# A change to a kernel

A Trainium2 kernel in Tile. Each change is traced through the code before it is run; then its result is given, and at the end why.

## The inputs

From the reference program:

~~~python
D_MODEL = 1024
BATCH = 1
SEQ = 1024
DEPTH = 1
GRID_W = 64
CTX_LEN = 256
D_MIX = D_MODEL
SSD_WIDTH = D_MIX // 2
SSD_HEADDIM = 64
SSD_HEADS = SSD_WIDTH // SSD_HEADDIM
SSD_GROUPS = 2
HEADS_PER_GROUP = SSD_HEADS // SSD_GROUPS
SSD_STATE = 128
SSD_CONV = 3
SSD_CHUNK = 128
XBC_WIDTH = SSD_WIDTH + 2 * SSD_GROUPS * SSD_STATE
FNET_WIDTH = D_MIX // 4
FNET_GROUPS = 4
FNET_GDIM = FNET_WIDTH // FNET_GROUPS
POOL_WINDOWS = (2, 4, 8, 16)
POOL_WIDTH = D_MIX // 4
POOL_GDIM = POOL_WIDTH // len(POOL_WINDOWS)
D_FF = 256 * ((8 * D_MODEL // 3 + 255) // 256)
FFN_CONV = 3
OFF_Z = 0
OFF_XBC = OFF_Z + SSD_WIDTH
OFF_DT = OFF_XBC + XBC_WIDTH
OFF_FNET = OFF_DT + 2 * SSD_HEADS
OFF_POOL = OFF_FNET + FNET_WIDTH
N_IN = OFF_POOL + POOL_WIDTH
ALPHA = (2.0 * DEPTH) ** 0.25
BETA = (8.0 * DEPTH) ** -0.25
EPS = 1e-6
kernel_name = "hybrid_ssd_fourier_pool_convffn_prefix"
~~~

The reference program's inputs, by name, type and shape:

~~~text
x: float32 [1, 1024, 1024]
c: float32 [1, 1024]
ctx: float32 [1, 256, 1024]
c_ctx: float32 [1024]
w_ada: float32 [1, 1024, 6144]
b_ada: float32 [1, 6144]
w_in: float32 [1, 1024, 2064]
ssd_conv_w: float32 [1, 3, 1024]
ssd_conv_b: float32 [1, 1024]
ssd_dt_bias: float32 [1, 2, 8]
ssd_a_log: float32 [1, 2, 8]
ssd_d: float32 [1, 8]
ssd_norm_w: float32 [1, 512]
fnet_w: float32 [1, 4, 64, 64]
pool_w: float32 [1, 4, 64, 64]
pool_scale: float32 [1, 256]
w_out: float32 [1, 1024, 1024]
ln1_g: float32 [1, 1024]
ln1_b: float32 [1, 1024]
ffn_w_up: float32 [1, 1024, 5632]
ffn_conv_w: float32 [1, 3, 3, 5632]
ffn_conv_b: float32 [1, 5632]
ffn_w_down: float32 [1, 2816, 1024]
ln2_g: float32 [1, 1024]
ln2_b: float32 [1, 1024]
~~~

## The kernel

This version passes the check below. Parts that the changes do not touch are left out, as marked.

~~~python
import math
from contextlib import ExitStack
import concourse.bass as bass
import concourse.tile as tile
from concourse import mybir
from concourse._compat import with_exitstack
F32 = mybir.dt.float32
F32R = mybir.dt.float32r
AF = mybir.ActivationFunctionType
ALU = mybir.AluOpType
PSUM = bass.MemoryType.PSUM
P = 128
D = 1024
T = 1024
NT = T // P
KD = D // P
NCTX = 256
DFF = 2816
NPAIR = DFF // P
ALPHA = 2.0 ** 0.25
EPS = 1e-6
def rev_ap(t, hi, n):
    a = t[:, hi : hi + 1]
    return bass.AP(a.tensor, a.offset, [list(a.ap[0]), [-1, n]])
@with_exitstack
# ... lines 26 to 30 left out
):
    nc = tc.nc
    V, S, G, TE = nc.vector, nc.scalar, nc.gpsimd, nc.tensor
    dbg = dbg or {}
    def dump(name, ap):
        if name in dbg:
            nc.sync.dma_start(dbg[name], ap)
    x, ctx_in = x[0], ctx_in[0]
    w_ada, b_ada, w_in, w_out = w_ada[0], b_ada, w_in[0], w_out[0]
    w_up, w_down = ffn_w_up[0], ffn_w_down[0]
    cp = ctx.enter_context(tc.tile_pool(name="cp", bufs=1))
    hp = ctx.enter_context(tc.tile_pool(name="hp", bufs=1))
    ps = ctx.enter_context(tc.tile_pool(name="ps", bufs=1, space=PSUM))
    sm = ctx.enter_context(tc.tile_pool(name="sm", bufs=2))
    qp = ctx.enter_context(tc.tile_pool(name="qp", bufs=1))
    slx = ExitStack()
    sl = slx.enter_context(tc.tile_pool(name="sl", bufs=1))
    def psa(name):
        return ps.tile([P, 1024], F32, tag="A", name=name, bufs=3)
    def psb(name):
        return ps.tile([P, 512], F32, tag="B", name=name, bufs=2)
    def qt(tag, name, shape=(P, 1024), dt=F32):
        return qp.tile(list(shape), dt, tag=tag, name=name)
    rings = {"raw": ("wr0", "wr1"), "W": ("W0", "W1"), "EM": ("EM0", "EM1"), "wp": ("w0", "w1")}
    turn = {}
    def ring(key, name, shape=(P, 1024), dt=F32):
        i = turn[key] = turn.get(key, -1) + 1
        return qt(rings[key][i % len(rings[key])], name, shape, dt)
    def half(tag, name, shape=(P, 512), dt=F32):
        return sl.tile(list(shape), dt, tag=tag, name=name, bufs=2)
    mat = cp.tile([P, 4, P], F32, name="mat")
    nc.sync.dma_start(mat, k_mat)
    ident, tri_f, tri_b, ones = mat[:, 0, :], mat[:, 1, :], mat[:, 2, :], mat[:, 3, :]
    prow = qt("q15", "prow", [P, P])
    V.memset(prow, 0.0)
    r0 = 0
    for src in (c, c_ctx, ssd_conv_w, ssd_conv_b, ssd_norm_w, pool_scale, b_ada[:, 0:2048]):
        v = src
        while len(v.shape) > 1 and v.shape[0] == 1:
            v = v[0]
        v = v.rearrange("t (r q) -> (t r) q", q=P) if len(v.shape) == 2 else v.rearrange("(r q) -> r q", q=P)
        n = v.shape[0]
        nc.sync.dma_start(prow[r0 : r0 + n, :], v)
        r0 += n
    tp = psb("prow_t")
    TE.transpose(tp[:, :P], prow, ident)
    col = cp.tile([P, 70], F32, name="col")
    V.tensor_copy(col, tp[:, :70])
    V.tensor_scalar(col[:, 62:70], col[:, 62:70], 1.0, None, op0=ALU.add)
    sil = cp.tile([P, KD, 32], F32, tag="sil", name="sil")
# ... lines 81 to 83 left out
    def cw(tap, tl):
        return col[:, 16 + tap * 8 + tl : 17 + tap * 8 + tl]
    def cb(tl):
        return col[:, 40 + tl : 41 + tl]
    def htile(tag, name):
        return hp.tile([P, KD, 512], F32R, tag=tag, name=name)
    def newton(r, v, n, name):
        t = sm.tile([P, n], F32, tag=f"rt{n}", name=f"{name}_t")
        V.tensor_tensor(t, r, r, op=ALU.mult)
        V.tensor_tensor(t, t, v, op=ALU.mult)
        V.tensor_scalar(t, t, -0.5, 1.5, op0=ALU.mult, op1=ALU.add)
        q = sm.tile([P, n], F32, tag=f"rq{n}", name=f"{name}_q")
        V.tensor_tensor(q, r, t, op=ALU.mult)
        return q
    def rstd(var, n, name, scale=1.0):
        v = sm.tile([P, n], F32, tag=f"rv{n}", name=f"{name}_v")
        V.tensor_scalar(v, var, scale, EPS, op0=ALU.mult, op1=ALU.add)
        s = sm.tile([P, n], F32, tag=f"rs{n}", name=f"{name}_s")
        S.activation(s, v, AF.Sqrt)
        r = sm.tile([P, n], F32, tag=f"rr{n}", name=f"{name}_r")
        V.reciprocal(r, s)
        return newton(r, v, n, name)
    def ln_stats(srcs, name):
        n = len(srcs)
        mv = sm.tile([P, n, 2], F32, tag=f"bmv{n}", name=f"{name}_mv")
        for i, src in enumerate(srcs):
            st = sm.tile([P, 2, 6], F32, tag="bst", name=f"{name}_st{i}")
            for j in range(2):
                V.bn_stats(st[:, j, :], src[:, j * 512 : (j + 1) * 512])
            V.bn_aggr(mv[:, i, :], st)
        r = rstd(mv[:, :, 1], n, name)
        nmr = sm.tile([P, n], F32, tag=f"nmr{n}", name=f"{name}_nmr")
        V.scalar_tensor_tensor(nmr, mv[:, :, 0], -1.0, r, op0=ALU.mult, op1=ALU.mult)
        return mv[:, :, 0], r, nmr
    def mod_transpose(xns, c0, name):
        n = len(xns)
        w, kk = n * P, 8 // n
        pt = psa(name)
        for k in range(kk):
            for i, xn in enumerate(xns):
                TE.transpose(pt[:, k * w + i * P : k * w + i * P + P], xn[:, (c0 + k) * P : (c0 + k + 1) * P], ident)
        return pt
    def mod_split(pt, n, c0, sc, sh, hi, lo, tmps, lo_eng):
        w, kk = n * P, 8 // n
        per = 512 // w
        for h in range(2):
            k0 = c0 + h * per
            tmp = tmps()
            a = hi(k0, k0 + per)
            for k in range(per):
                src = pt[:, (h * per + k) * w : (h * per + k + 1) * w]
                S.activation(a[:, k, :], src, AF.Identity, bias=sh(k0 + k), scale=sc(k0 + k))
                V.tensor_scalar(tmp[:, k * w : k * w + w], src, sc(k0 + k), sh(k0 + k), op0=ALU.mult, op1=ALU.add)
            lo_eng().tensor_tensor(lo(k0, k0 + per), tmp[:, 0:512].rearrange("p (k n) -> p k n", n=w), a.bitcast(F32),
                                   op=ALU.subtract)
    def cycle(*items):
        st = [-1]
        def nxt():
            st[0] += 1
            return items[st[0] % len(items)]
        return nxt
    def split(raw, hi, lo, eng=None):
        S.activation(hi, raw, AF.Identity)
        (eng or G).tensor_tensor(lo, raw, hi.bitcast(F32), op=ALU.subtract)
    ZW = 264
    def wraw(name):
        return ring("raw", name, [P, 4, ZW])
    wtags = cycle(("wh0", "wl0"), ("wh1", "wl1"))
    def wblock(c0, name, tags=None):
        raw = wraw(f"{name}_r")
        rv = raw[:].rearrange("p a b -> p (a b)")[:, 0:1024].rearrange("p (k n) -> p k n", n=P)
        nc.sync.dma_start(rv, w_in[:, c0 : c0 + P].rearrange("(k p) n -> p k n", p=P))
        th, tl = tags or wtags()
        wh, wl = qt(th, f"{name}_h", [P, KD, P], F32R), qt(tl, f"{name}_l", [P, KD, P], F32R)
        split(rv, wh[:], wl[:])
        return wh, wl
    def zload(j, q):
        raw = wraw(f"zb{j}{q}_r")
        rows = w_in[q * 512 : (q + 1) * 512, :].rearrange("(k p) n -> p k n", p=P)
        if j == 0:
            nc.sync.dma_start(raw[:, :, 0:16], rows[:, :, 1536:1552])
            nc.sync.dma_start(raw[:, :, 16:ZW], rows[:, :, 0:248])
        else:
            nc.sync.dma_start(raw, rows[:, :, 248:512])
        return raw
    def zsplit(j, q, raw, tags):
        wh, wl = qt(tags[0], f"zb{j}{q}_h", [P, 4, ZW], F32R), qt(tags[1], f"zb{j}{q}_l", [P, 4, ZW], F32R)
        split(raw[:], wh[:], wl[:])
        return wh, wl
    xr = {}
    def load_x(t):
        xr[t] = qt(f"q{t}", f"xr{t}")
        nc.sync.dma_start(xr[t], x[t * P : (t + 1) * P, :])
    wa = {}
    watag = cycle(*(f"q{i}" for i in range(8, 14)))
    def load_wa(hf, kk):
        wa[hf, kk] = qt(watag(), f"wa{hf}{kk}", [P, 2, 512])
        src = w_ada[kk * P : (kk + 1) * P, 0:2048].rearrange("p (s n) -> p s n", s=2)
        nc.sync.dma_start(wa[hf, kk], src[:, :, hf * 512 : hf * 512 + 512])
    zb = {}
    for t in range(4):
        load_x(t)
    zr = [zload(0, q) for q in range(2)]
    for kk in range(KD):
        load_wa(0, kk)
    for q in range(2):
        zb[0, q] = zsplit(0, q, zr[q], wtags())
    for kk in range(KD):
        load_wa(1, kk)
    for t in range(4, 8):
        load_x(t)
    zr = [zload(1, q) for q in range(2)]
    for q in range(2):
        zb[1, q] = zsplit(1, q, zr[q], (f"X{2 * q}", f"X{2 * q + 1}"))
    ctxr = [qt(f"q{14 + a}", f"ctxr{a}") for a in range(2)]
    for a in range(2):
        nc.sync.dma_start(ctxr[a], ctx_in[a * P : (a + 1) * P, :])
    hh = [htile("H0", "hh0"), htile("H1", "hh1")]
    hl = [htile("H2", "hl0"), htile("H3", "hl1")]
    ada1 = sl.tile([P, 2, 8, 2], F32, name="ada1")
    def ada_half(hf):
        pm = psb(f"pm{hf}")
        for kk in range(KD):
            for s in range(2):
                TE.matmul(pm[32 * s : 32 * s + 32, :], sil[:, kk, :], wa[hf, kk][:, s, :], start=kk == 0,
                          stop=kk == KD - 1)
        arow = half("xw", f"arow{hf}")
        V.tensor_copy(arow[0:64, :], pm[0:64, :])
        pcol = psb(f"pcol{hf}")
        for q in range(4):
            TE.transpose(pcol[:, q * 64 : q * 64 + 64], arow[0:64, q * P : q * P + P], ident[0:64, 0:64])
        f = slice(hf * 4, hf * 4 + 4)
        pcv = pcol[:, 0:256].rearrange("p (q s j) -> p s q j", s=2, j=32)
        bias = col[:, 54:70].rearrange("p (s f) -> p s f", s=2)[:, :, f]
        V.tensor_tensor(ada1[:, :, f, :], pcv[:, :, :, 0:2], bias.unsqueeze(3).broadcast_to([P, 2, 4, 2]), op=ALU.add)
    tmps = cycle(lambda: half("xw", "ht"), lambda: half("bc", "ht"))
    def latents(gi, c0s):
        for c0 in c0s:
            pt = mod_transpose([xr[4 * gi + i] for i in range(4)], c0, f"h{gi}_{c0}")
            mod_split(pt, 4, c0, lambda k: ada1[:, 1, k, 0:1], lambda k: ada1[:, 0, k, 0:1],
                      lambda a, b: hh[gi][:, a:b, :], lambda a, b: hl[gi][:, a:b, :], lambda: tmps()(),
                      cycle(G, V, G))
    def norm(dst, src, mu, r, nmr, i, eng):
        if eng is S:
            S.activation(dst, src, AF.Identity, bias=nmr[:, i : i + 1], scale=r[:, i : i + 1])
        else:
            eng.tensor_scalar(dst, src, mu[:, i : i + 1], r[:, i : i + 1], op0=ALU.subtract, op1=ALU.mult)
    st = ln_stats([xr[t] for t in range(4)], "ln1_0")
    for i in range(4):
        norm(xr[i], xr[i], *st, i, V)
    def d3(name):
        return sl.tile([P, 10, 16], F32, name=name)
    dtr = sl.tile([P, 10, 16], F32, tag="dtr", name="dtr")
    zs = nc.dram_tensor("z_scratch", [T, 512], F32, kind="Internal").ap()
    def dt_perm(ap):
        return ap.rearrange("p (d g h) -> p d g h", d=2, g=2)
    def dt_out(tl):
        return dtr[:, tl, :].rearrange("p (g d h) -> p d g h", d=2, g=2)
    def zmm(pt, j, t, k, first, last):
        wh, wl = zb[j, k // 4]
        ah = hh[t // 4][:, k, (t % 4) * P : (t % 4 + 1) * P]
        al = hl[t // 4][:, k, (t % 4) * P : (t % 4 + 1) * P]
        for i, (a, b) in enumerate(((ah, wh), (ah, wl), (al, wh))):
            TE.matmul(pt[:, j * 512 : j * 512 + ZW], a, b[:, k % 4, :], start=first and i == 0, stop=last and i == 2)
    def z_out(t, pt):
        V.tensor_copy(dt_out(t), dt_perm(pt[:, 0:16]))
        zst = ring("EM", f"zst{t}", [P, 512])
        S.activation(zst[:, 0:248], pt[:, 16:ZW], AF.Silu)
        S.activation(zst[:, 248:512], pt[:, 512 : 512 + ZW], AF.Silu)
        nc.sync.dma_start(zs[t * P : (t + 1) * P, :], zst)
    ada_half(0)
    latents(0, (0, 2))
    ada_half(1)
    latents(0, (4, 6))
    st = ln_stats([xr[t] for t in range(4, 8)], "ln1_1")
    for i in range(4):
        norm(xr[4 + i], xr[4 + i], *st, i, S if i % 2 else V)
    for t in range(4):
        pt = psa(f"pz{t}")
        for j in range(2):
            for k in range(KD):
                zmm(pt, j, t, k, k == 0, k == KD - 1)
        z_out(t, pt)
    latents(1, (0, 2, 4, 6))
    hch = [qt(f"q{8 + i}", f"hch{i}", [P, 4, NCTX], F32R) for i in range(2)]
    hcl = [qt(f"q{10 + i}", f"hcl{i}", [P, 4, NCTX], F32R) for i in range(2)]
    st = ln_stats([ctxr[0], ctxr[1]], "ln1_2")
    for i in range(2):
        norm(ctxr[i], ctxr[i], *st, i, S if i % 2 else V)
    adar = nc.dram_tensor("ada_scratch", [32, P], F32, kind="Internal").ap()
    aacc = {}
    ptags = [("W0", "W1", "q1", "q2", "q3")[i % 5] for i in range(10)]
    ptags += [("W0", "W1", "X0", "X1", "X2", "X3")[i % 6] for i in range(22)]
    def ada_piece(i):
        j, kk, q = i // 16, (i % 16) // 2, i % 2
        o = 2048 + j * 2048 + q * 1024
        if i % 16 < 2:
# ... lines 281 to 283 left out
        t = qt(ptags[i], f"wad{i}")
        nc.sync.dma_start(t, w_ada[kk * P : (kk + 1) * P, o : o + 1024])
        av = aacc[j, q][:]
        if i % 2:
            S.activation(t, t, AF.Identity, scale=sil[:, kk, 0:1])
            G.tensor_tensor(av, av, t, op=ALU.add)
        else:
            V.scalar_tensor_tensor(av, t, sil[:, kk, 0:1], av, op0=ALU.mult, op1=ALU.add)
    def ada_rows(j):
        pt = psb(f"pada{j}")
        arw = half("xw", f"arw{j}")
        for b in range(4):
            TE.matmul(pt[32 * b : 32 * b + 32, :], ones[:, 0:32], aacc[j, b // 2][:, (b % 2) * 512 : (b % 2) * 512 + 512],
                      start=True, stop=True)
        S.copy(arw, pt)
        for b in range(4):
            nc.sync.dma_start(adar[j * 16 + b * 4 : j * 16 + b * 4 + 4, :].rearrange("(o a) b -> o (a b)", o=1),
                              arw[32 * b : 32 * b + 1, :])
    npiece = [0]
    def pieces(n):
        for _ in range(n):
            if npiece[0] < 32:
                ada_piece(npiece[0])
                npiece[0] += 1
    for t in range(4, 8):
        pt = psa(f"pz{t}")
        for j in range(2):
            for k in range(KD):
                zmm(pt, j, t, k, k == 0, k == KD - 1)
        z_out(t, pt)
        pieces(2)
    wnext = wblock(512 + 4 * P, "wx4", ("q12", "q13"))
    for c0 in (0, 4):
        pt = mod_transpose(ctxr, c0, f"hc_{c0}")
        mod_split(pt, 2, c0, lambda k: ada1[:, 1, k, 1:2], lambda k: ada1[:, 0, k, 1:2],
                  lambda a, b: hch[a // 4][:, a % 4 : a % 4 + b - a, :], lambda a, b: hcl[a // 4][:, a % 4 : a % 4 + b - a, :],
                  lambda: tmps()(), cycle(G, V))
    def proj_feat(w, pt, mids=()):
        mids = list(mids)
        wh, wl = w
        for k in range(KD):
            for i, (a, b) in enumerate(((wh, hh), (wh, hl), (wl, hh))):
                for q in range(2):
                    TE.matmul(pt[:, q * 512 : q * 512 + 512], a[:, k, :], b[q][:, k, :],
                              start=k == 0 and i == 0, stop=k == KD - 1 and i == 2)
            if k % 2 == 1 and mids:
                for f in mids.pop(0):
                    f()
    def proj_ctx(whk, wlk, pt):
        i = 0
        for k in range(KD):
            ch_, cl_ = hch[k // 4][:, k % 4, :], hcl[k // 4][:, k % 4, :]
            for a, b in ((whk(k), ch_), (whk(k), cl_), (wlk(k), ch_)):
                TE.matmul(pt[:, 0:NCTX], a, b, start=i == 0, stop=i == 23)
                i += 1
    def dt_ctx():
        pt = psb("pdtc")
        proj_ctx(lambda k: zb[0, k // 4][0][:, k % 4, 0:P], lambda k: zb[0, k // 4][1][:, k % 4, 0:P], pt)
        dct = half("xw", "dct", [P, NCTX])
        V.tensor_copy(dct[0:16, :], pt[0:16, 0:NCTX])
        return dct
    par = sl.tile([P, 40], F32, name="par")
    nc.sync.dma_start(par[:, 0:16], ssd_dt_bias[0].rearrange("d h -> (d h)").partition_broadcast(P))
    nc.sync.dma_start(par[:, 16:32], ssd_a_log[0].rearrange("d h -> (d h)").partition_broadcast(P))
    nc.sync.dma_start(par[:, 32:40], ssd_d[0].partition_broadcast(P))
    dcol = par[:, 32:40]
    pe = sl.tile([P, 2, 17], F32, name="pe")
    nc.sync.dma_start(pe, k_pool)
    parp = sl.tile([P, 32], F32, name="parp")
# ... lines 353 to 355 left out
    def b10(ap):
        return ap.unsqueeze(1).broadcast_to([P, 10, 16])
    dtv, etot, ecs, ncs = (d3(n) for n in ("dtv", "etot", "ecs", "ncs"))
    nea = sl.tile([P, 16], F32, name="nea")
    wdec = sl.tile([P, 10, 16], F32, name="wdec")
    scr = nc.dram_tensor("cs_scratch", [P, P], F32, kind="Internal").ap()
    dts = {}
    def dsel(ap, d):
        return ap.rearrange("p (t d h) -> p t d h", d=2, h=4)[:, :, d, :]
    def dv(t, tl, d):
        return t[:, tl, :].rearrange("p (g d h) -> p g d h", g=2, d=2)[:, :, d, :]
    def decay_a(dct):
        for j in range(2):
            pt = psb(f"pdct{j}")
            TE.transpose(pt[:, 0:16], dct[0:16, j * P : (j + 1) * P], ident[0:16, 0:16])
            V.tensor_copy(dt_out(8 + j), dt_perm(pt[:, 0:16]))
        dtmp = qt("q15", "dtmp", [P, 6, 10, 16])
        dt1, dt2, dt3, dA, cs, tot = (dtmp[:, i] for i in range(6))
        V.tensor_tensor(dtr, dtr, b10(parp[:, 0:16]), op=ALU.add)
        V.tensor_scalar(dt1, dtr, -1.0, None, op0=ALU.mult)
        V.tensor_tensor(dt1, dt1, dtr, op=ALU.min)
        S.activation(dt1, dt1, AF.Exp)
        S.activation(nea, parp[:, 16:32], AF.Exp)
        V.tensor_scalar(dt2, dt1, 2.0, None, op0=ALU.add)
        V.reciprocal(dt3, dt2)
        V.tensor_tensor(dt1, dt1, dt3, op=ALU.mult)
        V.tensor_tensor(dt2, dt1, dt1, op=ALU.mult)
# ... lines 383 to 385 left out
        V.scalar_tensor_tensor(dt3, dt3, 1.0, dt1, op0=ALU.add, op1=ALU.mult)
        V.tensor_scalar(dtr, dtr, 0.0, None, op0=ALU.max)
        V.scalar_tensor_tensor(dtv, dt3, 2.0, dtr, op0=ALU.mult, op1=ALU.add)
# ... lines 389 to 391 left out
    def decay_b():
        dAf = dts["dA"].rearrange("p t n -> p (t n)")
        cs, tot = dts["cs"], dts["tot"]
        pt = psb("pcs")
        TE.matmul(pt[:, 0:160], tri_f, dAf, start=True, stop=True)
        TE.matmul(pt[:, 160:320], tri_b, dAf, start=True, stop=True)
# ... lines 398 to 405 left out
        V.tensor_tensor(wdec, tot, cs, op=ALU.subtract)
        S.activation(wdec, wdec, AF.Exp)
        V.tensor_tensor(wdec, wdec, dtv, op=ALU.mult)
        V.tensor_tensor(dv(wdec, 8, 0), dv(wdec, 8, 0), dv(etot, 9, 0), op=ALU.mult)
        V.tensor_tensor(dv(wdec, 9, 1), dv(wdec, 9, 1), dv(etot, 8, 1), op=ALU.mult)
    def decay_c():
        csf = dts["cs"].rearrange("p t n -> p (t n)")
        pt = psb("pcsT")
        TE.transpose(pt[:, 0:P], csf[:, 0:128], ident)
        csT = half("xw", "csT", [P, P])
        V.tensor_copy(csT, pt[:, 0:P])
        nc.sync.dma_start(scr, csT)
    blocks = [("B", 4), ("C", 6), ("B", 5), ("C", 7), ("x", 0), ("x", 1), ("x", 2), ("x", 3)]
    bT, cT, btok, xtok = [None] * 2, [None] * 2, [None] * 2, [None] * 4
    btc = sl.tile([P, 2, 256], F32, name="btc")
    xtc = [None]
    def xch(ch):
        return xtok[ch // 2][:, ch % 2, :]
    def conv1d(pt, n, tl, acc):
        S.activation(acc[:, 0:n], pt[:, 0:n], AF.Identity, bias=cb(tl), scale=cw(1, tl))
        V.scalar_tensor_tensor(acc[:, 1:n], pt[:, 0 : n - 1], cw(0, tl), acc[:, 1:n], op0=ALU.mult, op1=ALU.add)
        V.scalar_tensor_tensor(acc[:, 0 : n - 1], pt[:, 1:n], cw(2, tl), acc[:, 0 : n - 1], op0=ALU.mult, op1=ALU.add)
        S.activation(acc[:, 0:n], acc[:, 0:n], AF.Silu)
    def block_a(bi, w, mids):
        kind, tl = blocks[bi]
        pt = psa(f"px{tl}")
        proj_feat(w, pt, mids)
        if kind == "B":
            dst = bT[tl - 4] = qt(f"q{tl - 4}", f"bT{tl}")
        elif kind == "C":
            dst = cT[tl - 6] = qt(f"q{tl - 4}", f"cT{tl}")
        else:
            dst = qt(f"q{6 + tl % 2}", f"cv{tl}")
        acc = None
# ... lines 440 to 469 left out
    ms = nc.dram_tensor("m_scratch", [NT, P, 1024], F32, kind="Internal").ap()
    def chunk_pre(ch, g):
# ... lines 472 to 475 left out
        E, U = eu[:, 0], eu[:, 1]
        gt = sl.tile([P, 2, P], F32, tag="gt", name=f"gt{ch}{g}")
# ... lines 478 to 493 left out
        G.tensor_tensor(U, U, E, op=ALU.mult)
# ... lines 495 to 497 left out
    def pre(n):
        return [lambda a=pres.pop(0): chunk_pre(*a) for _ in range(min(n, len(pres)))]
    dct = [None]
    def dtc():
        dct[0] = dt_ctx()
# ... lines 503 to 516 left out
    ss = nc.dram_tensor("s_scratch", [NT, P, 2, 512], F32, kind="Internal").ap()
    def xweight(eng, src, tl, d, name):
        xw = half("xw", name, [P, 2, 256])
        eng.tensor_tensor(xw[:].rearrange("p g (h q) -> p g h q", q=64),
                          src.rearrange("p (g h q) -> p g h q", g=2, q=64),
                          dv(wdec, tl, d).unsqueeze(3).broadcast_to([P, 2, 4, 64]), op=ALU.mult)
        return xw
    stag = [cycle("q6", "q7"), cycle("q12", "q13")]
    state = [None, None]
    def init_state(d):
        pt = psb(f"pinit{d}")
        xw = [xweight(V if j else G, xtc[0][:, j, :], 8 + j, d, f"xwc{d}{j}") for j in range(2)]
        for g in range(2):
            for j in range(2):
                TE.matmul(pt[:, g * 256 : g * 256 + 256], btc[:, j, g * P : g * P + P], xw[j][:, g, :],
                          start=j == 0, stop=j == 1)
        state[d] = qt(stag[d](), f"st{d}_0", [P, 2, 256])
        S.copy(state[d], pt[:].rearrange("p (g n) -> p g n", g=2))
        nc.sync.dma_start(ss[7 * d][:, d, :], state[d][:].rearrange("p g n -> p (g n)"))
# ... lines 536 to 538 left out
        pt = psb(f"pst{d}_{ch}")
        for g in range(2):
            TE.matmul(pt[:, g * 256 : g * 256 + 256], btok[g][:, ch, :], xw[:, g, :], start=True, stop=True)
        dst, src = qt(stag[d](), f"st{d}_{n + 1}", [P, 2, 256]), state[d]
# ... lines 543 to 548 left out
    def steps(n):
        return [lambda: state_step(n, 0), lambda: state_step(n, 1)]
    PQW = [None]
    def four_weights():
        pq = qt("q15", "PQW", [P, 768])
        G.memset(pq, 0.0)
        PQ = pq[:, 0:512].rearrange("p (j q n) -> p j q n", j=2, q=2)
# ... lines 556 to 560 left out
        pt = psb("pPQ")
# ... lines 562 to 565 left out
        for j in range(2):
            for g in range(2):
                r = slice(g * 64, g * 64 + 64)
                V.tensor_copy(PQ[r, j, :, r], pt[r, j * 128 : j * 128 + 128].rearrange("p (q d) -> p q d", q=2))
        for gi in range(4):
            r = slice((gi % 2) * 64, (gi % 2) * 64 + 64)
            nc.sync.dma_start(pw[r, gi // 2, r], pool_w[0, gi])
        PQW[0] = (PQ, pw)
    def four_fold(j, f, tag):
# ... lines 575 to 583 left out
        ex = sm.tile([P, 4], F32, tag="fex", name=f"fex{j}")
# ... lines 585 to 589 left out
    def four_chan(j, feo, ex):
        PQ = PQW[0][0]
        ftt = qt("q6", f"ft{j}")
        ft = ftt[:].rearrange("p (n q d) -> p n q d", q=2, d=P)
        for h in range(2):
            pt = psb(f"pft{j}{h}")
            for n in range(2):
                for q in range(2):
# ... lines 598 to 600 left out
            S.copy(ftt[:, h * 512 : h * 512 + 512], pt)
        pt = psb(f"pex{j}")
        TE.matmul(pt[:, 0:2], PQ[:, j, 0, :], ex[:, 0:2], start=True, stop=True)
        yx = sm.tile([P, 3], F32, tag="fyx", name=f"fyx{j}")
# ... lines 605 to 607 left out
    def four_dft(j, y):
        ft, yx = fts[j]
        py = psa(f"py{j}")
        for nt in range(4):
            tab = ring("W", f"dft{j}{nt}", [P, 2, 512])
            nc.sync.dma_start(tab, k_dft[:, nt])
            for q in range(2):
# ... lines 615 to 617 left out
        def strided(ap, first, step, n):
            a = ap[:, first : first + 1]
            return bass.AP(a.tensor, a.offset, [list(a.ap[0]), [step, n]])
        for par_ in range(2):
            sc = yx[:, 0:1] if par_ == 0 else yx[:, 2:3]
            V.scalar_tensor_tensor(strided(y, par_, 2, 256), strided(py, par_, 2, 256), sc, strided(yo, par_, 2, 256),
                                   op0=ALU.add, op1=ALU.add)
            n = 255 if par_ == 0 else 256
            k1 = 510 if par_ == 0 else 511
            V.scalar_tensor_tensor(strided(y, 1024 - k1, 2, n), strided(py, k1, -2, n), sc, strided(yo, k1, -2, n),
                                   op0=ALU.add, op1=ALU.subtract)
        V.tensor_copy(y[:, 512:513], yx[:, 1:2])
    W = T + 32
    def proj_p(j, w, mids):
        pt = psa(f"pp{j}")
        proj_feat(w, pt, mids)
        t = qt(f"q{8 + j}", f"pT{j}", [P, W])
        G.memset(t[:, 0:16], 0.0)
        G.memset(t[:, T + 16 : W], 0.0)
        S.copy(t[:, 16 : T + 16], pt)
        return t
    def pool_sums(j, p):
        def wt(name):
            return ring("W", f"{name}_{j}", [P, W])
        s2, s4 = wt("s2"), wt("s4")
        V.tensor_tensor(s2[:, 1:W], p[:, 1:W], p[:, 0 : W - 1], op=ALU.add)
        up = slice(64, P)
        if j == 0:
            V.tensor_tensor(s4[up, 2 : W - 1], s2[up, 3:W], s2[up, 1 : W - 2], op=ALU.add)
            sums = (s2, s4)
        else:
            V.tensor_tensor(s4[:, 2 : W - 1], s2[:, 3:W], s2[:, 1 : W - 2], op=ALU.add)
            s8 = wt("s8")
# ... lines 651 to 662 left out
    def pool_mix(j, p):
        pw = PQW[0][1]
        pt = psa(f"ppool{j}")
        for q in range(2):
            TE.matmul(pt[:, q * 512 : q * 512 + 512], pw[:, j, :], p[:, 16 + q * 512 : 528 + q * 512], start=True,
                      stop=True)
        S.activation(p[:, 0:T], pt, AF.Identity, scale=col[:, 52 + j : 53 + j])
    zzt = cycle(*(["bc"]))
    yT = [None] * 4
    ytag = {2: "q0", 3: "q12", 1: "q13", 0: "q7"}
    lastc = [None]
    loads = {}
    def chunk_load(ch):
        M = ring("EM", f"M{ch}", [P, 8, P])
        nc.sync.dma_start(M[:].rearrange("p a b -> p (a b)"), ms[ch])
        st = ring("S", f"S{ch}", [P, 2, 512])
        nc.sync.dma_start(st, ss[ch])
        zz = half("bc", f"z{ch}")
        nc.sync.dma_start(zz, zs[ch * P : (ch + 1) * P, :])
        loads[ch] = M, st, zz
    rings["S"] = ("q10", "q11")
    rings["t1"] = ("q4", "q5")
    def chunk_y(ch):
        l = slice(ch * P, ch * P + P)
        xt = xch(ch)
        M, st, zz = loads[ch]
        y = half("xw", f"y{ch}")
        G.tensor_tensor(y[:].rearrange("p (h q) -> p h q", q=64), xt.rearrange("p (h q) -> p h q", q=64),
                        dcol.unsqueeze(2).broadcast_to([P, 8, 64]), op=ALU.mult)
        po = psa(f"po{ch}")
        for g in range(2):
            for d in range(2):
                TE.matmul(po[:, (g * 2 + d) * 256 : (g * 2 + d) * 256 + 256], cT[g][:, l],
                          st[:, d, g * 256 : g * 256 + 256], start=True, stop=True)
        pd = psb(f"pd{ch}")
        for i in range(8):
            TE.matmul(pd[:, i * 64 : i * 64 + 64], M[:, i, :], xt[:, i * 64 : i * 64 + 64], start=True, stop=True)
        t1 = ring("t1", f"t1_{ch}", [P, 2, 2, 256])
        V.tensor_tensor(t1[:].rearrange("p g d (h q) -> p (g d h) q", q=64), po[:].rearrange("p (a q) -> p a q", q=64),
                        ecs[:, ch, :].unsqueeze(2).broadcast_to([P, 16, 64]), op=ALU.mult)
        yv = y[:].rearrange("p (g n) -> p g n", g=2)
        V.tensor_tensor(y, y, pd, op=ALU.add)
        for d in range(2):
            G.tensor_tensor(yv, yv, t1[:, :, d, :], op=ALU.add)
        V.tensor_tensor(y, y, zz, op=ALU.mult)
        ssq = sm.tile([P, 2], F32, tag="ss", name=f"ss{ch}")
        for g in range(2):
            S.activation(zz[:, g * 256 : g * 256 + 256], y[:, g * 256 : g * 256 + 256], AF.Square,
                         accum_out=ssq[:, g : g + 1])
        v = sm.tile([P, 2], F32, tag="sv", name=f"sv{ch}")
        V.tensor_scalar(v, ssq, 1.0 / 256.0, EPS, op0=ALU.mult, op1=ALU.add)
        r = sm.tile([P, 2], F32, tag="sr", name=f"sr{ch}")
        S.activation(r, v, AF.Ln)
        S.activation(r, r, AF.Exp, scale=-0.5)
        r = newton(r, v, 2, f"ssn{ch}")
        V.tensor_tensor(yv, yv, r.unsqueeze(2).broadcast_to([P, 2, 256]), op=ALU.mult)
        return ch, y
    def chunk_out(ch, y):
        py = psb(f"pyt{ch}")
        for k in range(4):
            TE.transpose(py[:, k * P : k * P + P], y[:, k * P : k * P + P], ident)
        if yT[ch // 2] is None:
            yT[ch // 2] = qt(ytag[ch // 2], f"yT{ch // 2}", [P, 4, 256])
        V.tensor_tensor(yT[ch // 2][:, :, (ch % 2) * P : (ch % 2) * P + P], py[:].rearrange("p (k n) -> p k n", n=P),
                        col[:, 48:52].unsqueeze(2).broadcast_to([P, 4, P]), op=ALU.mult)
    def Y(i):
        def f():
            if i < NT:
                cur = chunk_y(order[i])
            if i > 0:
                chunk_out(*lastc[0])
            if i < NT:
                lastc[0] = cur
            if i + 2 < NT:
                chunk_load(order[i + 2])
        return f
# ... lines 739 to 741 left out
    w, wnext = wnext, wblock(1552 + P, "wf1")
    pf = psa("pf0")
    proj_feat(w, pf, [rest[0:1], [lambda: block_b(*prev)], [lambda: init_state(0)], [lambda: init_state(1)] + rest[1:2]])
    f0 = four_fold(0, pf, "q14")
    w, wnext = wnext, wblock(1808, "wp0")
    pf = psa("pf1")
    proj_feat(w, pf, [steps(0) + rest[2:3], steps(1), steps(2) + rest[3:], steps(3)])
    chunk_load(order[0])
# ... lines 750 to 754 left out
    pool_sums(0, p0)
    p1 = proj_p(1, wnext, [[Y(1)], [lambda: four_dft(0, f0[0])], [Y(2)], []])
    four_chan(1, *f1)
    Y(3)()
    pool_sums(1, p1)
    four_dft(1, f1[0])
    Y(4)()
    pool_mix(0, p0)
    Y(5)()
    Y(6)()
    pool_mix(1, p1)
    Y(7)()
    Y(8)()
    wotag = [("wh0", "wl0"), ("wh1", "wl1"), ("X2", "X3"), ("q6", "q15"), ("q4", "q5"), ("X0", "X1"), ("q10", "q11"),
             ("q2", "q3")]
    KO = (4, 0, 1, 2, 3, 6, 5, 7)
    rings["wraw"] = ("wr0", "wr1", "W0", "W1")
    wo = {}
    for i, k in enumerate(KO):
        raw = ring("wraw", f"wor{k}")
        nc.sync.dma_start(raw, w_out[k * P : (k + 1) * P, :])
        wo[k] = qt(wotag[i][0], f"woh{k}", dt=F32R), qt(wotag[i][1], f"wol{k}", dt=F32R)
        split(raw[:], wo[k][0][:], wo[k][1][:], V if i % 2 else G)
    yh, yl = [None, None], [None, None]
    leng = cycle(G, V)
    for q in (1, 0):
        yh[q], yl[q] = htile(f"H{q}", f"yh{q}"), htile(f"H{2 + q}", f"yl{q}")
        for pr in (2 * q, 2 * q + 1):
            s = slice((pr % 2) * 256, (pr % 2) * 256 + 256)
            split(yT[pr][:], yh[q][:, 0:4, s], yl[q][:, 0:4, s], leng())
        for i, yy in enumerate((f0[0], f1[0], p0, p1)):
            split(yy[:, q * 512 : q * 512 + 512], yh[q][:, 4 + i, :], yl[q][:, 4 + i, :], leng())
    for j in range(2):
        dump(f"yh{j}", yh[j][:].bitcast(F32)); dump(f"yl{j}", yl[j][:].bitcast(F32))
    slx.close()
    post = ctx.enter_context(tc.tile_pool(name="post", bufs=1, reuse_waits="tile"))
    g1b = qt("EM0", "g1b")
    nc.sync.dma_start(g1b, adar[0:8, :].rearrange("a b -> (a b)").partition_broadcast(P))
    lng = qt("EM1", "ln1g")
    nc.sync.dma_start(lng, ln1_g[0].partition_broadcast(P))
    lnb = post.tile([P, D], F32, tag="p1", name="ln1b")
    nc.sync.dma_start(lnb, ln1_b[0].partition_broadcast(P))
    a2r = post.tile([16, P], F32, tag="p2", name="a2r")
    nc.sync.dma_start(a2r, adar[8:24, :])
    xatag = ("q7", "q13", "q9", "q8", "q1", "q14", "q12", "q0")
    xa = [None] * NT
    xnc = cycle(lambda n: qt("W0", n), lambda n: qt("W1", n), lambda n: post.tile([P, D], F32, tag="p0", name=n))
    def out_mm(pt, t, k, first, last):
        q = t // 4
        a = yh[q][:, k, (t % 4) * P : (t % 4 + 1) * P]
        b = yl[q][:, k, (t % 4) * P : (t % 4 + 1) * P]
        for i, (u, v) in enumerate(((a, wo[k][0]), (a, wo[k][1]), (b, wo[k][0]))):
            for nb in range(2):
                TE.matmul(pt[:, nb * 512 : nb * 512 + 512], u, v[:, nb * 512 : nb * 512 + 512],
                          start=first and i == 0, stop=last and i == 2)
    def out_tiles(ts):
        for t in ts:
            xa[t] = qt(xatag[t], f"xa{t}")
            nc.sync.dma_start(xa[t], x[t * P : (t + 1) * P, :])
        pts = [psa(f"pout{t}") for t in ts]
        for i, k in enumerate(KO):
            for t, pt in zip(ts, pts):
                out_mm(pt, t, k, i == 0, i == KD - 1)
        for t, pt in zip(ts, pts):
            z = xnc()(f"z{t}")
            V.tensor_tensor(z, pt, g1b, op=ALU.mult)
            V.scalar_tensor_tensor(xa[t], xa[t], ALPHA, z, op0=ALU.mult, op1=ALU.add)
    def post1(ts):
        st = ln_stats([xa[t] for t in ts], f"pn1_{ts[0]}")
        for i, t in enumerate(ts):
            norm(xa[t], xa[t], *st, i, S)
            G.tensor_tensor(xa[t], xa[t], lng, op=ALU.mult)
            (G if i == 0 else V).tensor_tensor(xa[t], xa[t], lnb, op=ALU.add)
        st = ln_stats([xa[t] for t in ts], f"ln2_{ts[0]}")
        xns = []
        for i, t in enumerate(ts):
            xn = xnc()(f"xn{t}")
            norm(xn, xa[t], *st, i, S)
            xns.append(xn)
        return xns
    h2h, h2l = [None, None], [None, None]
    rings["ht2"] = ("wr0", "wr1")
    def post2(ts, xns):
        q = ts[0] // 4
        if h2h[q] is None:
            h2h[q], h2l[q] = htile(f"H{q}", f"h2h{q}"), htile(f"H{2 + q}", f"h2l{q}")
        o = (min(ts) % 4) * P
        xs = [xn for _, xn in sorted(zip(ts, xns), key=lambda a: a[0])]
        for c0 in (0, 4):
            pt = mod_transpose(xs, c0, f"h2_{ts[0]}_{c0}")
            mod_split(pt, 2, c0, lambda k: ada2[:, 8 + k : 9 + k], lambda k: ada2[:, k : k + 1],
                      lambda a, b: h2h[q][:, a:b, o : o + 2 * P], lambda a, b: h2l[q][:, a:b, o : o + 2 * P],
                      lambda: ring("ht2", "h2t"), lambda: G)
    out_tiles((7, 6, 5))
    n76 = post1((7, 6))
    pt = psb("pa2")
    TE.transpose(pt[:, 0:16], a2r, ident[0:16, 0:16])
    ada2 = cp.tile([P, 16], F32, name="ada2")
    V.tensor_copy(ada2[:, 0:8], pt[:, 0:8])
    V.tensor_scalar(ada2[:, 8:16], pt[:, 8:16], 1.0, None, op0=ALU.add)
    out_tiles((4,))
    n54 = post1((5, 4))
    out_tiles((3,))
    post2((7, 6), n76)
    out_tiles((2,))
    n32 = post1((3, 2))
    post2((5, 4), n54)
    out_tiles((1, 0))
    n10 = post1((1, 0))
    post2((3, 2), n32)
    NCT = 2 * NPAIR
    chan = [(n // 2) + (n % 2) * NPAIR for n in range(NCT)]
    utags = cycle(("wh0", "wl0"), ("wh1", "wl1"))
    def up_weights(n):
        ct = chan[n]
        raw = ring("ht2", f"wur{ct}", [P, KD, P])
        nc.sync.dma_start(raw, w_up[:, ct * P : (ct + 1) * P].rearrange("(k p) n -> p k n", p=P))
        th, tl = utags()
        wh, wl = qt(th, f"wuh{ct}", [P, KD, P], F32R), qt(tl, f"wul{ct}", [P, KD, P], F32R)
        split(raw[:], wh[:], wl[:])
        return wh, wl
    cvtag = cycle("p0", "p1", "p2")
    def cvt(name, shape=(P, T)):
        return post.tile(list(shape), F32, tag=cvtag(), name=name)
    ffc = cp.tile([P, 440], F32, tag="sil", name="ffc")
    ffr = post.tile([110, 4, P], F32, tag="p2", name="ffr")
# ... lines 881 to 885 left out
    g2b = post.tile([P, D], F32, tag="p3", name="g2b")
    nc.sync.dma_start(g2b, adar[24:32, :].rearrange("a b -> (a b)").partition_broadcast(P))
    taps = [(dy, dx) for dy in (-1, 0, 1) for dx in (-1, 0, 1) if (dy, dx) != (0, 0)]
    units = []
    seen = set()
    def down_unit(u):
        group, t, nb = u
        pt = psb(f"pdn{group[0][0]}_{t}_{nb}")
        n = 3 * len(group)
        i = 0
        s = slice(nb * 512, nb * 512 + 512)
        for _, gh, gl, wh, wl in group:
# ... lines 898 to 901 left out
        if (t, nb) in seen:
            V.tensor_tensor(xa[t][:, s], xa[t][:, s], pt, op=ALU.add)
        else:
            V.scalar_tensor_tensor(xa[t][:, s], xa[t][:, s], ALPHA, pt, op0=ALU.mult, op1=ALU.add)
            seen.add((t, nb))
    def conv2d(pt, ct, parts=1):
# ... lines 908 to 911 left out
        for h in range(parts):
# ... lines 913 to 915 left out
            for dy, dx in taps:
                w = (dy + 1) * 3 + dx + 1
                r0, r1 = max(a, -dy), min(b, 16 - max(0, dy))
                c0, c1 = max(0, -dx), 64 - max(0, dx)
                dst = av[:, r0:r1, c0:c1]
                V.scalar_tensor_tensor(dst, pv[:, r0 + dy : r1 + dy, c0 + dx : c1 + dx],
                                       ffc[:, w * 44 + ct : w * 44 + ct + 1], dst, op0=ALU.mult, op1=ALU.add)
        return acc
    gtags = [("X0", "X1", "X2", "X3"), ("q2", "q3", "q4", "q5"), ("q6", "q10", "q11", "q15"), ("EM0", "EM1", "W0", "W1")]
    def up_half(pt, w, q):
        for k in range(KD):
            for j, (a, b) in enumerate(((w[0], h2h), (w[0], h2l), (w[1], h2h))):
                TE.matmul(pt[:, q * 512 : q * 512 + 512], a[:, k, :], b[q][:, k, :],
                          start=k == 0 and j == 0, stop=k == KD - 1 and j == 2)
    wu = {0: up_weights(0), 1: up_weights(1)}
    first = [psa("pu_0"), psa("pu_1")]
    for n in range(2):
        up_half(first[n], wu[n], 1)
    pt = psb("pffc")
    for j in range(4):
        TE.transpose(pt[:, j * 110 : j * 110 + 110], ffr[:, j, :], ident[0:110, 0:110])
    V.tensor_copy(ffc, pt[:, 0:440])
    post2((1, 0), n10)
    for q in range(2):
        dump(f"h2h{q}", h2h[q][:].bitcast(F32)); dump(f"h2l{q}", h2l[q][:].bitcast(F32))
    HOLD = NCT - 4
    group, queue, acc_v = [], [], None
    for n in range(NCT):
# ... lines 944 to 947 left out
        if n < 2:
            pt = first[n]
            up_half(pt, w, 0)
        else:
            pt = psa(f"pu{ct}")
            for k in range(KD):
                for j, (a, b) in enumerate(((w[0], h2h), (w[0], h2l), (w[1], h2h))):
                    for q in range(2):
                        TE.matmul(pt[:, q * 512 : q * 512 + 512], a[:, k, :], b[q][:, k, :],
                                  start=k == 0 and j == 0, stop=k == KD - 1 and j == 2)
                if k % 2 == 1 and units and n < HOLD + 0:
                    down_unit(units.pop(0))
        parts = 2 if n == NCT - 1 else 1
        acc = conv2d(pt, ct, parts)
        units.extend(queue)
# ... lines 963 to 968 left out
        for h in range(parts):
# ... lines 970 to 972 left out
            split(acc[:, s], gh[:, s], gl[:, s])
        raw = ring("ht2", f"wdr{i}")
        nc.sync.dma_start(raw, w_down[i * P : (i + 1) * P, :])
        G.tensor_tensor(raw, raw, g2b, op=ALU.mult)
# ... lines 977 to 987 left out
    for u in queue:
        down_unit(u)
        _, t, nb = u
# ... lines 991 to 995 left out
        else:
            sc = cvt(f"lnsc{t}")
            acc2 = sm.tile([P, 2], F32, tag="lnacc", name=f"lnacc{t}")
            S.activation(sc, z, AF.Identity, accum_out=acc2[:, 0:1])
            nmu = sm.tile([P, 1], F32, tag="nmu", name=f"nmu{t}")
# ... lines 1001 to 1003 left out
            nmr = sm.tile([P, 1], F32, tag="nmr1", name=f"nmr{t}")
            V.tensor_tensor(nmr, nmu, r, op=ALU.mult)
        S.activation(z, z, AF.Identity, bias=nmr, scale=r)
        G.tensor_tensor(z, z, lng, op=ALU.mult)
# ... lines 1008 to 1038 left out
_INS = ["x", "c", "ctx", "c_ctx", "w_ada", "b_ada", "w_in", "ssd_conv_w", "ssd_conv_b", "ssd_dt_bias", "ssd_a_log",
        "ssd_d", "ssd_norm_w", "fnet_w", "pool_w", "pool_scale", "w_out", "ln1_g", "ln1_b", "ffn_w_up", "ffn_conv_w",
        "ffn_conv_b", "ffn_w_down", "ln2_g", "ln2_b"]
_CONSTS = ["k_mat", "k_dft", "k_c64", "k_pool"]
_OUTS = [((1, T, D), "float32")]
def kernel(**inputs):
# ... lines 1045 to 1052 left out
    for name in _INS + _CONSTS:
        a = _np.ascontiguousarray(cst[name] if name in cst else inputs[name])
        arrays[f"in_{name}_dram"] = a
        args.append(nc.dram_tensor(f"in_{name}_dram", a.shape, _mybir.dt.from_np(a.dtype), kind="ExternalInput").ap())
    for i, (shape, dtype) in enumerate(_OUTS):
        dt = _mybir.dt.from_np(_np.dtype(dtype))
        args.append(nc.dram_tensor(f"out_{i}_dram", shape, dt, kind="ExternalOutput").ap())
# ... lines 1060 to 1065 left out
~~~

## The check

Each version is built for the chip and then run in the instruction-level simulator with its race detector on. The run must end, and the outputs must be finite and agree with the reference within bounds. A version can fail by a data race, a semaphore race, a deadlock, NaN or inf, wrong values, a read of memory that it has not written, or a refusal by the build. The simulator fills memory that was never written with NaN and refuses most reads of bytes that still belong to an earlier tile. Tile gives a tile its slot at its first write; tiles of one tag take their slots in the order in which the code first writes them, while other ready work may be reordered; a deadlock over slots is found when the kernel is built. The race detector takes semaphore waits and drains, with what follows from them, as order. Queue order serves between TensorE's matmuls and transposes, except in the row-tile case below; on another engine it does not order a compute instruction's write after an earlier compute instruction's read, whatever the distance. It also counts as data races, when nothing orders them, two engines on one PSUM bank and 32-partition quadrant, reads included; two matmuls from different row tiles of one tiling mode into one bank and quadrant; and two Pool instructions in which different Q7 cores both read or both write the same 16 partitions, the cores being counted from each operand's start partition. A wait on an engine's compute instruction covers its earlier compute instructions. Most reads of SBUF or PSUM bytes last written under another tensor's name are refused, padding included.

## Change 1, to the kernel above

~~~diff
--- before.py
+++ after.py
@@ -46,9 +46,9 @@
     slx = ExitStack()
     sl = slx.enter_context(tc.tile_pool(name="sl", bufs=1))
     def psa(name):
-        return ps.tile([P, 1024], F32, tag="A", name=name, bufs=3)
+        return ps.tile([P, 1024], F32, tag="A", name=name, bufs=2)
     def psb(name):
-        return ps.tile([P, 512], F32, tag="B", name=name, bufs=2)
+        return ps.tile([P, 512], F32, tag="B", name=name, bufs=4)
     def qt(tag, name, shape=(P, 1024), dt=F32):
         return qp.tile(list(shape), dt, tag=tag, name=name)
     rings = {"raw": ("wr0", "wr1"), "W": ("W0", "W1"), "EM": ("EM0", "EM1"), "wp": ("w0", "w1")}
@@ -681,7 +681,7 @@
         nc.sync.dma_start(zz, zs[ch * P : (ch + 1) * P, :])
         loads[ch] = M, st, zz
     rings["S"] = ("q10", "q11")
-    rings["t1"] = ("q4", "q5")
+    rings["t1"] = ("q4",)
     def chunk_y(ch):
         l = slice(ch * P, ch * P + P)
         xt = xch(ch)
@@ -765,14 +765,17 @@
     pool_mix(1, p1)
     Y(7)()
     Y(8)()
-    wotag = [("wh0", "wl0"), ("wh1", "wl1"), ("X2", "X3"), ("q6", "q15"), ("q4", "q5"), ("X0", "X1"), ("q10", "q11"),
+    wotag = [("wh0", "wl0"), ("wh1", "wl1"), ("X2", "X3"), ("q6", "q15"), ("X0", "X1"), ("q4", "EM0"), ("q10", "q11"),
              ("q2", "q3")]
     KO = (4, 0, 1, 2, 3, 6, 5, 7)
     rings["wraw"] = ("wr0", "wr1", "W0", "W1")
     wo = {}
+    g1b = qt("q5", "g1b")
+    nc.sync.dma_start(g1b, adar[0:8, :].rearrange("a b -> (a b)").partition_broadcast(P))
     for i, k in enumerate(KO):
         raw = ring("wraw", f"wor{k}")
         nc.sync.dma_start(raw, w_out[k * P : (k + 1) * P, :])
+        (G if i % 2 else V).tensor_tensor(raw, raw, g1b, op=ALU.mult)
         wo[k] = qt(wotag[i][0], f"woh{k}", dt=F32R), qt(wotag[i][1], f"wol{k}", dt=F32R)
         split(raw[:], wo[k][0][:], wo[k][1][:], V if i % 2 else G)
     yh, yl = [None, None], [None, None]
@@ -788,8 +791,6 @@
         dump(f"yh{j}", yh[j][:].bitcast(F32)); dump(f"yl{j}", yl[j][:].bitcast(F32))
     slx.close()
     post = ctx.enter_context(tc.tile_pool(name="post", bufs=1, reuse_waits="tile"))
-    g1b = qt("EM0", "g1b")
-    nc.sync.dma_start(g1b, adar[0:8, :].rearrange("a b -> (a b)").partition_broadcast(P))
     lng = qt("EM1", "ln1g")
     nc.sync.dma_start(lng, ln1_g[0].partition_broadcast(P))
     lnb = post.tile([P, D], F32, tag="p1", name="ln1b")
@@ -816,9 +817,7 @@
             for t, pt in zip(ts, pts):
                 out_mm(pt, t, k, i == 0, i == KD - 1)
         for t, pt in zip(ts, pts):
-            z = xnc()(f"z{t}")
-            V.tensor_tensor(z, pt, g1b, op=ALU.mult)
-            V.scalar_tensor_tensor(xa[t], xa[t], ALPHA, z, op0=ALU.mult, op1=ALU.add)
+            V.scalar_tensor_tensor(xa[t], xa[t], ALPHA, pt, op0=ALU.mult, op1=ALU.add)
     def post1(ts):
         st = ln_stats([xa[t] for t in ts], f"pn1_{ts[0]}")
         for i, t in enumerate(ts):
@@ -845,14 +844,14 @@
             mod_split(pt, 2, c0, lambda k: ada2[:, 8 + k : 9 + k], lambda k: ada2[:, k : k + 1],
                       lambda a, b: h2h[q][:, a:b, o : o + 2 * P], lambda a, b: h2l[q][:, a:b, o : o + 2 * P],
                       lambda: ring("ht2", "h2t"), lambda: G)
-    out_tiles((7, 6, 5))
+    out_tiles((7, 6))
     n76 = post1((7, 6))
     pt = psb("pa2")
     TE.transpose(pt[:, 0:16], a2r, ident[0:16, 0:16])
     ada2 = cp.tile([P, 16], F32, name="ada2")
     V.tensor_copy(ada2[:, 0:8], pt[:, 0:8])
     V.tensor_scalar(ada2[:, 8:16], pt[:, 8:16], 1.0, None, op0=ALU.add)
-    out_tiles((4,))
+    out_tiles((5, 4))
     n54 = post1((5, 4))
     out_tiles((3,))
     post2((7, 6), n76)
~~~

### Trace

1. The hunks, in order.
- `psa`: tag "A" goes from 3 to 2 slots of [P, 1024] F32 (4 KiB, two banks each). `psb`: tag "B" goes from 2 to 4 slots of one bank.
- `rings["t1"]`: `("q4", "q5")` becomes `("q4",)`.
- `wotag`: entry 4 becomes ("X0","X1") and entry 5 ("q4","EM0"). `g1b` moves from EM0 to q5 and its DMA goes ahead of the `wo` loop. Each `raw` is multiplied in place by `g1b`.
- The old `g1b` tile and DMA are removed.
- `out_tiles`: `z` and its multiply are removed; V reads `pt` directly.
- Call order: `out_tiles((7, 6, 5))` becomes `((7, 6))`, and `((4,))` becomes `((5, 4))`.

2. PSUM space. Before: 3×2 + 2×1 = 8 banks. After: 2×2 + 4×1 = 8 banks. The Trainium skill's PSUM page gives 8 banks of 2 KiB per partition, so the pool fits exactly, and no build refusal follows from space.

3. With two A slots, every place that holds several A tiles needs a trip by hand. `out_tiles`: `pts = [psa(f"pout{t}") for t in ts]` then matmuls with k outer. For (7, 6) two tiles are open together, for (5, 4) two, (3,) one, (2,) one, (1, 0) two. Each closes at its last k and is freed by `V.scalar_tensor_tensor(xa[t], xa[t], ALPHA, pt, ...)`, which needs only `xa[t]` from a DMA and the finished matmuls. The old triple (7, 6, 5) opened three together in code order; the new calls open at most two.

4. `proj_p(1, wnext, [[Y(1)], [four_dft(0)], [Y(2)], []])`: `pp1` is first written at k=0 and stays open through the projection. Inside it `po1`, `py0` and `po2` are written in turn. With two slots, `po1` takes the other one and is freed by the `t1` multiply on V; then `py0` takes it and is freed by the strided V operations; then `po2`. None of these frees depends on `pp1` finishing. This closes as slower but live. The `block_a`/`block_b` pairing is partly left out, and no claim is made on it.

5. The t1 ring of one tag: `t1_{ch}` in q4 is read by `G.tensor_tensor(yv, yv, t1[:, :, d, :], ...)` twice, and the next chunk's t1 waits for those. The reads depend on `y` and `pd`, not on the next t1. It closes.

6. `g1b` in q5: its bytes come from `adar[0:8]`, written by `ada_rows(0)` through `adar[j * 16 + b * 4 : ...]` with b = 0, 1. The DMA moves only past the `wo` loop and the `yh`/`yl` splits, and neither of those prints an `adar` write. The call of `ada_rows` is in left-out lines. q5's next printed user is `gtags[1]`, after all eight multiplies have read `g1b`. No cycle appears: the `wo` tiles use X0, X1, q4 and EM0, and none of these needs q5 back. EM0 was an M-ring slot, whose last reader is a chunk's `pd` matmul.

7. The arithmetic. Before: (Σ y·w)·g1b by output column. After: Σ y·(w·g1b), with the column gate along the free axis of `raw` [P, 1024], the same 1024 columns. `split` then takes hi and lo from the scaled `raw`. The result is equal up to rounding. The multiply in place has two SBUF inputs on all 128 partitions, legal on V and on G. The direct V read has one PSUM tensor input (`pt`), and the PSUM page permits one.

8. `xnc` now rotates only through xn: xn7 W0, xn6 W1, xn5 p0, xn4 W0. Does xn4, which needs xn7's slot, lock? xn7 is released by the transposes of `post2((7, 6), n76)` for c0 = 0 and 4. Those need A slots: `pout3` and `h2_7_0` share the two, and `h2_7_4` takes the slot freed by `V.scalar_tensor_tensor` on `xa[3]`. That operation does not read xn4. xn4's norm therefore gets its slot in the end, and the question closes without a cycle.

9. The start of the FFN, unchanged in text but dependent on the A count:
`first = [psa("pu_0"), psa("pu_1")]`
`for n in range(2): up_half(first[n], wu[n], 1)`
`up_half(..., 1)` writes columns 512 to 1023 of each tile. At their first writes `pu_0` and `pu_1` take A slots; with two slots, both are now taken. Next comes `post2((1, 0), n10)`, which calls `mod_transpose(xs, c0, ...)` for c0 = 0, and that does `pt = psa(name)` followed by TE transposes into it: a third A tile.

10. Can either holder be released before that third tile is written? `pu_0` is used again in the loop: `if n < 2: pt = first[n]; up_half(pt, w, 0)`, then `conv2d(pt, ct, parts)`. A tile is released after all its accessors, so the release of `pu_0` follows `up_half(first[0], w, 0)`. That one issues `TE.matmul(pt[:, 0:512], a[:, k, :], b[0][:, k, :], ...)` with b = `h2h` and `h2l`, reading all 512 columns of `h2h[0]` for every k.

11. Who writes `h2h[0]`? `post2((3, 2), n32)` has o = (2 % 4)·128 = 256 and writes columns 256 to 511. `post2((1, 0), n10)` has o = 0 and writes columns 0 to 255, through `mod_split` reading its `pt`. So `pu_0` is released only after the matmuls on `h2h[0]`; those need `mod_split` of `h2_1_0` and `h2_1_4`; these need `pt` to have a slot; and that slot must come from `pu_0` or `pu_1`. `pu_1` has the same need at n = 1. The circle is closed.

12. Could reordering avoid it? Tiles of one tag are first written in code order: `pu_0`, `pu_1`, then `h2_1_0`. The transposes cannot take a slot ahead of the `up_half` writes, so the order is fixed. With three slots, `h2_1_0` took the third, `mod_split` emptied it, and `h2_1_4` followed; hence the earlier version ran. The two extra B slots are of another tag and cannot serve `psa`.

13. The remaining places. In the main loop for n ≥ 2 only one new `pu` tile is filled at a time, beside the one in `conv2d`, so two slots would do. `down_unit` uses B. `latents` and the context transposes take one A tile per call, emptied by S and V. Nothing else printed holds three.

14. Weighing: the space, the q5 and EM0 moves, the folded gate and the xn rotation all close. The slot circle of `pu_0`, `pu_1` and `h2_1_0` is certain on every schedule and is met while the kernel is being built. The forecast is a deadlock over the "A" slots.

Verdict before the run: it deadlocks (chance of passing: 3 in 100).

### Result

The version deadlocked.

~~~text
DeadlockException: Deadlock detected!
Tile h2_1_0_4191 (needed by I-4192, InstMatmult from kernel.py::124) is waiting for a slot of tag 'A' of pool 'ps' (bufs=2); all of that tag's slots are held by pu_0_4135, pu_1_4136.
If the tiles on a line above must be live at the same time, raise bufs= for their tag or give some of them another tag.
  line 1059, in kernel: with _tile.TileContext(nc) as tc:
~~~

## Trying a fix

Steps 9 to 12 found this fault. The message's `h2_1_0_4191` is the third A tile, opened in `mod_transpose` by `post2((1, 0), n10)`; `pu_0_4135` and `pu_1_4136` hold both slots of `bufs=2`. Opening `pu_1` after that call leaves one slot for the transposes.

~~~diff
--- before.py
+++ after.py
@@ -928,7 +928,6 @@
                           start=k == 0 and j == 0, stop=k == KD - 1 and j == 2)
     wu = {0: up_weights(0), 1: up_weights(1)}
-    first = [psa("pu_0"), psa("pu_1")]
-    for n in range(2):
-        up_half(first[n], wu[n], 1)
+    first = [psa("pu_0")]
+    up_half(first[0], wu[0], 1)
     pt = psb("pffc")
     for j in range(4):
@@ -936,4 +935,6 @@
     V.tensor_copy(ffc, pt[:, 0:440])
     post2((1, 0), n10)
+    first.append(psa("pu_1"))
+    up_half(first[1], wu[1], 1)
     for q in range(2):
         dump(f"h2h{q}", h2h[q][:].bitcast(F32)); dump(f"h2l{q}", h2l[q][:].bitcast(F32))
~~~

While `pu_0` stays open, `h2_1_0` and `h2_1_4` use the other A slot in turn, each emptied by `mod_split`; `pu_1` then takes it. Only `up_half` for `pu_0` waits on them, so the circle opens. PSUM stays at 8 banks and both halves of each product remain. The risk is a later slot circle or race in left-out FFN lines that the deadlock hid, which looks small. Chance of passing: 88 in 100.

The patched version passed the check.

The pass confirms that one early `pu` tile fits two A slots. "Only `up_half` for `pu_0` waits on them" is false: `pu_1`'s `up_half(pt, w, 0)` reads `h2h[0]` too. The patch cures the fault for the check; it was not run on a chip. It gives up queuing `pu_1`'s upper-half matmuls ahead of the last transposes. Taking `post2`'s transposes from `psb`, in two tiles of [P, 512] for each one of [P, 1024], is another place to mend.

## Why change 1 failed

Two rules decide the case: tiles of one tag are first written in code order, and a tile gives its slot back only after all its accessors. The first is stated with the check; the accessors are in the printed loop. Before the change, the third slot of `psa` protected these lines: the transposes could pass through it while both `pu` tiles stayed half filled.

On a chip. The build stops while the instructions are being ordered, so no program exists and nothing reaches a chip.

The trace in hindsight. Steps 9 to 12 decided it and hold. Step 13 is false in "`latents` and the context transposes take one A tile per call": `latents(0, (0, 2))` takes two, `latents(1, (0, 2, 4, 6))` four and the context loop two, each group one after another. Step 4 names "`po1`" and "`po2`", but the names come from `order`, which is not printed; its argument does not depend on them. The block pairing was rightly left open. The failing build did not test the q5 and EM0 moves, the folded gate or the single t1 slot for values or races. The patched version kept them all and passed, which supports them together but proves none of them alone.

To carry over. When a change lowers a tag's slot count, list the tiles of that tag that still have accesses to come across other calls. Where they fill all the slots, check whether those accesses need data that passes through another tile of the same tag.
